# A change to a kernel

A Trainium2 kernel in raw Bass. Each change is traced through the code before it is run; then its result is given, and at the end why.

## The inputs

From the reference program:

~~~python
D_MODEL = 1024
BATCH = 1
SEQ = 1024
DEPTH = 2
N_MIXERS = 2
EXPAND = 2
D_INNER = EXPAND * D_MODEL
HEAD_SIZE = 64
N_HEADS = D_INNER // HEAD_SIZE
LORA_DECAY = 64
LORA_A = 64
LORA_V = 32
N_LERP = 6
CONV_WIDTH = 3
N_RWKV = (DEPTH + 1) // 2
N_CONV = DEPTH // 2
RMS_EPS = 1e-6
GN_EPS = 64e-5
L2_EPS = 1e-12
DEPTH_2 = 1
D_MIX = D_MODEL
ATT_HEADS = 8
ATT_HEAD_DIM = 64
ATT_WIDTH = ATT_HEADS * ATT_HEAD_DIM
KV_LATENT = 128
IDX_HEADS = 8
IDX_DIM = 32
TOPK_MAX = 256
Q_BLOCK = 128
SSM_WIDTH = D_MIX - ATT_WIDTH
GROUP_CH = 16
N_GROUPS = SSM_WIDTH // GROUP_CH
STATE = 64
DT_MIN = 0.001
DT_MAX = 0.1
LN_EPS = 1e-5
DEEPNORM_ALPHA = (2 * DEPTH_2) ** 0.25
DEEPNORM_BETA = (8 * DEPTH_2) ** -0.25
SPLITS = (ATT_WIDTH, KV_LATENT, IDX_HEADS * IDX_DIM, IDX_DIM, IDX_HEADS, ATT_WIDTH, SSM_WIDTH, SSM_WIDTH)
D_IN = sum(SPLITS)
_drawn_inputs = setup_inputs
def setup_inputs(seed=0):
    out = dict(first_inputs(seed))
    for name, value in second_inputs(seed + 1).items():
        if name != "x":
            out[name + "_2"] = value
    return out
def setup_inputs(seed=0):
    import zlib
    import numpy as np
    out = dict(_drawn_inputs(seed))
    spreads = {}
    factors = {'a_w1': 4.399,
     'a_w2': 4.371,
     'a_lnw': 4.951,
     'a_lnb': 4.961,
     'b_norm': 2.926,
     'final_norm': 2.872,
     'kv_norm_g_2': 8.0,
     'w_uk_2': 3.329,
     'w_uv_2': 2.762,
     'log_dt_2': 64.0,
     'a_re_2': 64.0,
     'a_im_2': 64.0,
     'b_re_2': 64.0,
     'b_im_2': 64.0,
     'c_re_2': 64.0,
     'c_im_2': 64.0,
     'b_glu_2': 64.0,
     'ln_b_2': 5.699}
    for name, (base, spread) in spreads.items():
        noise = np.random.default_rng([zlib.crc32(name.encode()), seed]).standard_normal(out[name].shape)
        drawn = base * np.exp(spread * noise) if base else spread * noise
        out[name] = __import__('jax').numpy.asarray(drawn.astype(out[name].dtype))
    for name, factor in factors.items():
        out[name] = (out[name] * factor).astype(out[name].dtype)
    return out
~~~

## The kernel

This version passes the check below. Parts that the changes do not touch are left out, as marked.

~~~python
import math
from contextlib import ExitStack
import concourse.bass as bass
from concourse import mybir
F32 = mybir.dt.float32
F32R = mybir.dt.float32r
ACT = mybir.ActivationFunctionType
ALU = mybir.AluOpType
P = 128
SEQ = 1024
D = 1024
DI = 2048
ND = D // P
NF = DI // P
HEAD = 64
HALF = 512
NHALF = SEQ // HALF
CH = 64
NCH = 4
PASS = NCH * CH
NPASS = HALF // PASS
CONV = 3
# ... lines 23 to 36 left out
def build_constants(nc, sb, block, s, scratch, base):
# ... lines 38 to 44 left out
    def _(pool):
        count = [0]
# ... lines 47 to 50 left out
        def select(t, compare, base, pattern, mult, fill, blocks=None):
# ... lines 52 to 84 left out
        step(nc.gpsimd.tensor_tensor(work[:, :], k["b32"][:, :], k["b64"][:, :], ALU.subtract))
# ... lines 86 to 91 left out
def rwkv_block(nc, d, yd, base):
    with ExitStack() as ctx:
        def sb(name, shape, dt=F32):
            return ctx.enter_context(nc.sbuf_tensor("a_" + name, shape, dt))
        s = Semaphores(nc, "a_")
        bank = [ctx.enter_context(nc.psum_tensor(f"a_bank{i}", [P, HALF], F32)) for i in range(8)]
        VEC = ("a_w0", "a_a0", "a_kk", "a_ka", "a_rk", "a_lnw", "a_lnb")
        W0, A0, KK, KA, RK, LNW, LNB, HW0, HA0, OMKA = range(10)
        NVEC = 10
# ... lines 101 to 113 stand in the diff
            flat = scr[:, taken[0]:taken[0] + n]
            taken[0] += n
# ... lines 116 to 123 left out
            pair[i]["AR"] = part(NCH, 2, CH)
            pair[i]["pc"] = sb(f"p{i}_pc", [P, NVEC])
# ... lines 126 to 132 stand in the diff
        iv1, iv2, pr12 = (sb(n, [P, 2, NCH, CH]) for n in ("iv_1", "iv_2", "pr_12"))
        iv = {"S1": iv1[:, 0, :, :], "E1": iv1[:, 1, :, :], "S2": iv2[:, 0, :, :], "E2": iv2[:, 1, :, :], "X": sb("iv_X", [P, NCH, CH])}
# ... lines 135 to 149 left out
        w_in = d["a_w_in"][0].rearrange("j (k q) n -> j q k n", q=P)
        with nc.Block() as block:
            k = build_constants(nc, sb, block, s, [ends[:, 1, i * P:(i + 1) * P] for i in range(4)], base)
            @block.sync
            def _(sp):
                for i, n in enumerate(VEC):
                    src = d[n][0] if n != "a_rk" else d[n][0].rearrange("h n -> (h n)")
                    sp.dma_start(rows1[i * NF:(i + 1) * NF, :], src.rearrange("(r c) -> r c", c=P)).then_inc(s["rows"], 16)
                sp.dma_start(rows2[0:ND, :], d["a_norm"][0].rearrange("(r c) -> r c", c=P)).then_inc(s["rows"], 16)
                sp.dma_start(rows2[ND:7 * ND, :], d["a_mu"][0].rearrange("j (r c) -> (j r) c", c=P)).then_inc(s["rows"], 16)
                sp.dma_start(lwa1[:, :, w_rows], d["a_w1"][0].rearrange("(k q) n -> q k n", q=P)).then_inc(s["lora1"], 16)
                sp.dma_start(lwa1[:, :, a_rows], d["a_a1"][0].rearrange("(k q) n -> q k n", q=P)).then_inc(s["lora1"], 16)
# ... lines 162 to 169 left out
            def _(v):
                first = [("bd", 1), ("gs", 1), ("Yout", 1), ("tail", 2), ("Sc", 1), ("py", 1), ("prs", 1), ("var", 1)]
                first = [(s[name], count) for name, count in first]
                for i, (sem, count) in enumerate(first):
                    nc.vector.memset(iv["X"][:, 0, i:i + 1], 0.0).then_inc(sem, count)
# ... lines 175 to 177 left out
                nc.vector.memset(S4[:, 0, :], 0.0).then_inc(s["prk"], 1)
                nc.vector.memset(S4[:, 1, :], 0.0).then_inc(s["pv"], 1)
# ... lines 180 to 182 left out
                v.wait_ge(s["cols"], 1)
# ... lines 184 to 187 left out
                for cols, j in ((w_rows, 1), (a_rows, 4)):
                    nc.vector.tensor_tensor(lwa1m[:, :, cols], lwa1[:, :, cols], dcols[:, 1 + j, :].unsqueeze(2).to_broadcast([P, ND, LORA]), ALU.mult).then_inc(s["lora1m"], 1)
                v.wait_ge(s["lora1m"], 2)
                nc.vector.tensor_tensor(lwa1[:, :, :], lwa1[:, :, :], lwa1m[:, :, :], ALU.subtract)
# ... lines 192 to 195 left out
            def _(act):
                act.wait_ge(s["const"], 1)
                nc.scalar.activation(t["y"][:, 0:1], k["ident"][:, 0:1], ACT.Copy).then_inc(s["bonus_out"], 1)
        BLOCKS = [(slice(g * 32, (g + 1) * 32), slice(g % 2 * 32, g % 2 * 32 + 32)) for g in range(4)]
        HEADS = [slice(i * HEAD, (i + 1) * HEAD) for i in range(2)]
        NPS = SEQ // PASS
        STEPS = NPS * NF
        def steps(first, step):
# ... lines 204 to 209 stand in the diff
        with nc.Block() as block:
            @block.sync
            def _(sp):
                def store(n):
                    sp.wait_ge(s["tail"], n + 3)
# ... lines 215 to 239 stand in the diff
            @block.tensor
            def _(pe):
                mm, ident = nc.tensor.matmul, k["ident"]
                def turn_x(ps, i, bk):
                    pe.wait_ge(s["xsc"], ps + 1)
                    for c in (2 * i, 2 * i + 1):
                        for b in range(PASS // P):
                            o = c % 2 * PASS + b * P
                            r = nc.tensor.transpose(bank[bk][:, o:o + P], xtok[:, b, c * P:(c + 1) * P], ident[:, :])
                    r.then_inc(s["xT"], 1)
                def low_in(ps, lo, hi, bk=0):
                    for c in range(lo, hi):
                        pe.wait_ge(s["hTe"], ps * ND + c + 1)
                        mm(bank[bk][:, 0:PASS], lwa1[:, c, :], hT[:, c, 1:PASS + 1], start=(c == 0), stop=False)
                        r = mm(bank[bk][:, 0:PASS], lwa1m[:, c, :], hT[:, c, 0:PASS], start=False, stop=(c == ND - 1))
                    if hi == ND:
                        r.then_inc(s["lwa"], 1)
                def by_head(o, lhs, src):
                    for rows in HEADS:
                        r = mm(o[rows, :], lhs[rows, 0:HEAD], src[rows, :], start=True, stop=True)
# ... lines 260 to 266 stand in the diff
                    if m >= 2:
# ... lines 268 to 301 stand in the diff
                    there = m + 1
# ... lines 303 to 308 left out
                def normed(n):
                    there, copied, rates = n + 1, n + 2, min(n + 2, STEPS)
                    pe.wait_ge(s["ta"], rates)
                    pe.wait_ge(s["diag"], there)
                    pe.wait_ge(s["Yout"], copied)
                    for c in range(NCH):
                        for rows in HEADS:
                            r = mm(bank[6][rows, c * CH:(c + 1) * CH], t["y"][rows, c * CH:(c + 1) * CH], dg[rows, c, :], start=True, stop=True)
                    r.then_inc(s["prs"], 1)
                def scores(e, c):
                    for rows in HEADS:
                        r = mm(bank[3][rows, c * 2 * CH:(c + 1) * 2 * CH], e["B"][rows, c, :], e["AR"][rows, c, :, :].rearrange("p w t -> p (w t)"), start=True, stop=True)
                    for rows in HEADS:
                        o = mm(bank[4][rows, c * CH:(c + 1) * CH], e["AR"][rows, c, 0, :], e["B"][rows, c, :], start=True, stop=True)
# ... lines 323 to 325 left out
                def first(m):
# ... lines 327 to 341 stand in the diff
                    for c in range(NCH):
                        scores(e, c)
                def step(n, par, p, m, before):
                    bdt, e2 = pair[par], pair[1 - par]
                    ready = n + 1
                    def quad(bk, lhs, rhs, wide=CH, at=0):
                        for c in range(NCH):
                            for rows in HEADS:
                                r = mm(bank[bk][rows, at + c * wide:at + (c + 1) * wide], lhs[rows, c, :], rhs[rows, c, :], start=True, stop=True)
                        return r
                    def turn(bk, src, at=0, by=k["diag"]):
                        for c in range(NCH):
                            for rows in HEADS:
                                r = mm(bank[bk][rows, at + c * CH:at + (c + 1) * CH], src[rows, c, :], by[rows, :], start=True, stop=True)
# ... lines 356 to 366 left out
                    def corner(bk, lhs, rhs, inner):
                        for c in range(NCH):
                            for hd in range(2):
                                up, low = (slice(hd * HEAD + i * 32, hd * HEAD + (i + 1) * 32) for i in range(2))
                                src, left = (low, slice(0, 32)) if inner else (up, slice(0, 32))
# ... lines 372 to 393 left out
                    prep, at = prepared(n)
# ... lines 395 to 469 left out
                    if m is not None:
                        unit = m + 2
# ... lines 472 to 505 left out
            def _(act):
                a = nc.scalar.activation
                def squares(ps):
                    act.wait_ge(s["xtok"], 16 * ps + 16)
                    for b in range(PASS // P):
# ... lines 511 to 513 left out
                        a(junk, xtok[:, b, :], ACT.Square, accum_out=col2["sum"][:, b:b + 1]).then_inc(s["x2"], 1)
                def turned_x(ps, i, bk):
                    act.wait_ge(s["xT"], ps * (ND // 2) + i + 1)
                    act.wait_ge(s["hcol"], ps + 1)
                    for c in (2 * i, 2 * i + 1):
                        o = c % 2 * PASS
                        a(hT[:, c, 1:PASS + 1], bank[bk][:, o:o + PASS], ACT.Copy, scale=dcols[:, 0, c:c + 1]).then_inc(s["hTe"], 1)
                def low_out(ps, bk=0):
                    act.wait_ge(s["lwa"], ps + 1)
                    if ps:
                        act.wait_ge(s["pwa"], ps * NF)
                    a(hwa[a_rows, :], bank[bk][a_rows, 0:PASS], ACT.Copy)
                    a(hwa[w_rows, :], bank[bk][w_rows, 0:PASS], ACT.Tanh).then_inc(s["hwa"], 1)
                def rates(m, e):
                    act.wait_ge(s["pwa"], m + 1)
                    act.wait_ge(s["pc"], m + 1)
                    act.wait_ge(s["bd"], m + 1)
                    a(t["sg"][:, :], bank[0][:, 0:PASS], ACT.Tanh, bias=e["pc"][:, HW0:HW0 + 1], scale=0.5).then_inc(s["tw"], 1)
                    a(t["as"][:, :], bank[6][:, 0:PASS], ACT.Tanh, bias=e["pc"][:, HA0:HA0 + 1], scale=0.5).then_inc(s["ta"], 1)
                def decays(m, e):
                    act.wait_ge(s["Lp"], m + 1)
                    a(t["eLp"][:, :], t["eLp"][:, :], ACT.Exp, scale=-DECAY)
                    a(e["eL"][:, :], t["Ls"][:, :], ACT.Exp, scale=-DECAY)
                    a(t["eN"][:, :], t["Ls"][:, :], ACT.Exp, scale=DECAY).then_inc(s["eLN"], 1)
                def keys(m, e):
                    act.wait_ge(s["pk"], m + 1)
                    a(t["ksq"][:, :], bank[1][:, 0:PASS], ACT.Square, scale=e["pc"][:, KK:KK + 1]).then_inc(s["ksq"], 1)
                    a(t["kk"][:, :], bank[1][:, 0:PASS], ACT.Copy, scale=e["pc"][:, KK:KK + 1]).then_inc(s["kr"], 1)
                def vals(m, e):
                    act.wait_ge(s["pv"], m + 2)
                    act.wait_ge(s["bv"], m + 1)
                    a(e["v"][:, :], bank[1][:, 0:PASS], ACT.Copy).then_inc(s["vcp"], 1)
# ... lines 546 to 551 stand in the diff
                    a(e["gs"][:, :], bank[2][:, 0:PASS], ACT.Tanh, scale=0.5).then_inc(s["tg"], 1)
                def first(m):
                    e = pair[m % 2]
# ... lines 555 to 567 stand in the diff
                        return a(tile[:, :, :].rearrange("p a b -> p (a b)"), bank[bk][:, 0:PASS], ACT.Copy, scale=scale).then_inc(s[done], 1)
                    def four(bk):
# ... lines 570 to 580 stand in the diff
                    act.wait_ge(s["X1"], ready)
# ... lines 582 to 587 stand in the diff
                        keys(m, e)
                    act.wait_ge(s["pZY"], 2 * n + 1)
# ... lines 590 to 593 left out
                    a(iv["Z"][:, :, CH // 2:], four(4)[:, :, CH // 2:], ACT.Copy).then_inc(s["Zc"], 1)
                    act.wait_ge(s["pZY"], 2 * n + 2)
                    a(iv["Y"][:, :, 0:CH // 2], four(3)[:, :, 0:CH // 2], ACT.Copy).then_inc(s["ZY"], 1)
                    act.wait_ge(s["pW0"], ready)
                    copy(pr["W0"], 7, "W0c")
# ... lines 599 to 613 stand in the diff
                    act.wait_ge(s["prs"], n + 1)
                    act.wait_ge(s["var"], n + 1)
                    for c in range(NCH):
                        cols = slice(c * CH, (c + 1) * CH)
                        o = a(t["ysq"][:, cols], bank[2][:, cols], ACT.Square, accum_out=col4["sum"][:, c:c + 1])
                    o.then_inc(s["ysq"], 1)
                    a(t["y"][:, :], bank[2][:, 0:PASS], ACT.Copy).then_inc(s["Yout"], 1)
# ... lines 621 to 637 stand in the diff
                def first(m):
# ... lines 639 to 645 stand in the diff
                def step(n, par, p, m, before):
                    prep, at = prepared(n)
                    if before is not None:
# ... lines 649 to 659 stand in the diff
            @block.vector
            def _(v):
                tt, ts, stt = nc.vector.tensor_tensor, nc.vector.tensor_scalar, nc.vector.scalar_tensor_tensor
                def x_scales(ps):
                    v.wait_ge(s["x2"], (ps + 1) * (PASS // P))
                    ts(col2["var"][:, :], col2["sum"][:, :], 1.0 / D, RMS_EPS, ALU.mult, ALU.add).then_inc(s["xvar"], 1)
                    if ps:
                        v.wait_ge(s["lwa"], ps)
                        nc.vector.tensor_copy(hT[:, :, 0], hT[:, :, PASS]).then_inc(s["hcol"], 1)
                    else:
                        nc.vector.memset(hT[:, :, 0], 0.0).then_inc(s["hcol"], 1)
                def x_scaled(ps):
                    v.wait_ge(s["xrs"], ps + 1)
# ... lines 673 to 685 stand in the diff
                    v.wait_ge(s["tw"], m + 1)
                    ts(t["sg"][:, :], t["sg"][:, :], 0.5, 0.5, ALU.mult, ALU.add).then_inc(s["sgw"], 1)
# ... lines 688 to 692 left out
                    tt(t["eLp"][:, :], t["Ls"][:, :], t["sg"][:, :], ALU.subtract).then_inc(s["Lp"], 1)
# ... lines 694 to 700 left out
                def keys(m, e):
                    v.wait_ge(s["kf"], m + 1)
                    v.wait_ge(s["kr"], m + 1)
                    tt(t["k2"][:, :], bank[1][:, 0:PASS], t["k2"][:, :], ALU.mult).then_inc(s["k2"], 1)
                    tt(t["as"][:, :], t["as"][:, :], t["kk"][:, :], ALU.mult).then_inc(s["ka"], 1)
                    v.wait_ge(s["eLN"], m + 1)
                    side_by_side(e, 0, t["kk"], t["eLp"])
                    v.wait_ge(s["ka"], m + 1)
                    tt(t["as"][:, :], t["as"][:, :], t["eN"][:, :], ALU.mult).then_inc(s["kan"], 1)
                    v.wait_ge(s["k2"], m + 1)
                    by_chunk(e["K"], t["k2"], t["eN"])
                def bonus_keys(m, e):
                    v.wait_ge(s["prk"], m + 2)
                    stt(e["bon"][:, :], bank[0][:, 0:PASS], e["pc"][:, RK:RK + 1], t["k2"][:, :], ALU.mult, ALU.mult).then_inc(s["rkp"], 1)
# ... lines 715 to 724 left out
                def gate(m, e):
                    v.wait_ge(s["tg"], m + 1)
                    ts(e["gs"][:, :], e["gs"][:, :], 0.5, 0.5, ALU.mult, ALU.add).then_inc(s["sgg"], 1)
                    v.wait_ge(s["sgg"], m + 1)
                    tt(e["gs"][:, :], bank[2][:, 0:PASS], e["gs"][:, :], ALU.mult).then_inc(s["gs"], 1)
                def first(m):
                    e = pair[m % 2]
# ... lines 732 to 740 stand in the diff
                    unit_keys(m, e)
# ... lines 742 to 747 stand in the diff
                        ts(col4["var"][:, :], col4["sum"][:, :], 1.0 / HEAD, GN_EPS, ALU.mult, ALU.add).then_inc(s["var"], 1)
# ... lines 749 to 776 left out
                    def masked_heads(tile, bk, w, mask):
                        src = bank[bk][:, :].rearrange("p (c w t) -> p c w t", c=NCH, w=2)
# ... lines 779 to 785 left out
                    if prepared(n)[1] == 9:
                        x_scales(prepared(n)[0])
# ... lines 788 to 795 left out
                    if before is not None:
# ... lines 797 to 802 stand in the diff
                    add_to_x("X4", "pX4", "X2")
# ... lines 804 to 817 stand in the diff
                    add_to_x("X32", "pX32", "X8")
# ... lines 819 to 822 left out
                    for hd in range(2):
                        low = slice(hd * HEAD + 32, (hd + 1) * HEAD)
                        o = nc.vector.memset(iv["X"][low, :, 0:32], 0.0)
                    o.then_inc(s["X_zero"], 1)
                    v.wait_ge(s["pTT"], ready)
                    for hd in range(2):
                        up = slice(hd * HEAD, hd * HEAD + 32)
                        o = nc.vector.tensor_copy(iv["X"][up, :, 32:CH], four(3)[up, :, 32:CH])
# ... lines 831 to 838 stand in the diff
                    v.wait_ge(s["Sload"], ready)
# ... lines 840 to 845 left out
                    for c in range(NCH):
                        v.wait_ge(s["pS"], n * NCH + c + 1)
# ... lines 848 to 853 stand in the diff
                        tail(n, e)
                steps(first, step)
        s.give_back()
def mix_block(nc, d, yd, xT, rs, base):
    with ExitStack() as ctx:
        def sb(name, shape, dt=F32):
            return ctx.enter_context(nc.sbuf_tensor("m_" + name, shape, dt))
        s = Semaphores(nc, "m_")
        bank = [ctx.enter_context(nc.psum_tensor(f"m_bank{i}", [P, HALF], F32)) for i in range(4)]
# ... lines 863 to 865 left out
        wR, wL = ([sb(f"{n}{i}", [P, ND, P], F32R) for i in range(2)] for n in ("wR", "wL"))
# ... lines 867 to 876 left out
        def low(l, x, rounded):
            return nc.vector.tensor_tensor(l, x, rounded.bitcast(F32), ALU.subtract)
        with nc.Block() as block:
# ... lines 880 to 931 left out
            def _(act):
                def rounded(t):
# ... lines 934 to 958 left out
            def _(v):
                def low_out(t):
                    v.wait_ge(s["wR"], t + 1)
                    if t >= 2:
                        v.wait_ge(s["stage"], t - 1)
                    low(wL[t % 2][:, :, :], w[t % 2][:, :, :], wR[t % 2][:, :, :]).then_inc(s["wL"], 1)
# ... lines 965 to 985 left out
def conv_block(nc, d, xT, rs, base):
    with ExitStack() as ctx:
        def sb(name, shape, dt=F32):
            return ctx.enter_context(nc.sbuf_tensor("b_" + name, shape, dt))
        s = Semaphores(nc, "b_")
        bank = [ctx.enter_context(nc.psum_tensor(f"b_bank{i}", [P, HALF], F32)) for i in range(6)]
# ... lines 992 to 995 left out
        wR, wL = sb("wR", [P, 4, ND, P], F32R), sb("wL", [P, 4, ND, P], F32R)
# ... lines 997 to 1004 left out
        cols = sb("cols", [P, 2 * ND + CONV * NF])
# ... lines 1006 to 1009 left out
        w_in = d["b_w_in"][0].rearrange("(k q) n -> q k n", q=P)
# ... lines 1011 to 1017 left out
        def low(eng, l, x, rounded):
            return eng.tensor_tensor(l, x, rounded.bitcast(F32), ALU.subtract)
# ... lines 1020 to 1038 left out
        with nc.Block() as block:
# ... lines 1040 to 1082 left out
            def _(act):
# ... lines 1084 to 1087 left out
                def round_weights(h, f, i):
                    act.wait_ge(s[f"w{i}"], f * 16 + (16 * h * NF + 16))
                    act.wait_ge(s[f"p{i}"], f + (h * NF + 1))
                    act.wait_ge(s["pout"], h * ND + 2)
                    nc.scalar.activation(wR[:, i, :, :], w[:, i, :, :], ACT.Copy).then_inc(s[f"wR{i}"], 1)
# ... lines 1093 to 1143 left out
            def _(v):
                tt, ts, stt = nc.vector.tensor_tensor, nc.vector.tensor_scalar, nc.vector.scalar_tensor_tensor
# ... lines 1146 to 1160 left out
                def low_weights(h, f, i):
                    v.wait_ge(s[f"wR{i}"], f + (h * NF + 1))
                    low(nc.vector, wL[:, i, :, :], w[:, i, :, :], wR[:, i, :, :]).then_inc(s[f"wL{i}"], 1)
# ... lines 1164 to 1198 left out
                def low_out(h, j, i):
                    v.wait_ge(s["woR"], h * ND + j * 2 + i + 1)
                    low(nc.vector, woL[i], wo[i], woR[i]).then_inc(s["woL"], 1)
# ... lines 1202 to 1230 left out
GRP, STATES, GCH = 32, 64, 16
# ... lines 1232 to 1242 left out
SSM = 512
# ... lines 1244 to 1251 left out
        self.eng, self.sem, self.n = eng, sem, 0
# ... lines 1253 to 1256 left out
def s5_block(nc, d, xT, base, mixed, latent, gate_a):
    w_in = d["w_in_2"][0].rearrange("(k q) n -> q k n", q=P)
    with ExitStack() as outer:
        y2 = outer.enter_context(nc.sbuf_tensor("s_y2", [P, SUB, SSM], F32))
        with ExitStack() as ctx:
            def sb(name, shape, dt=F32):
                return ctx.enter_context(nc.sbuf_tensor("s_" + name, shape, dt))
# ... lines 1264 to 1275 left out
            def sp1(name, shape):
                return sub.enter_context(nc.sbuf_tensor("s_" + name, shape, F32))
# ... lines 1278 to 1286 left out
            tmp = sp1("tmp", [P, GRP * GCH])
            dr = sp1("dr", [GRP, GCH])
            dg = sp1("dg", [GCH, GRP])
            with nc.Block() as block:
# ... lines 1291 to 1343 left out
                def _(v):
                    ch = Chain(v, s["v"])
                    tt, ts, stt = nc.vector.tensor_tensor, nc.vector.tensor_scalar, nc.vector.scalar_tensor_tensor
# ... lines 1347 to 1422 left out
            with nc.Block() as block:
# ... lines 1424 to 1433 left out
                def _(pe):
                    def project(gb, i, lo, hi):
                        if lo == 0:
                            pe.wait_ge(s[f"wp{i}"], gb * 16 + 16)
                            pe.wait_ge(s["proj_out"], gb * len(PROJ) + i + 1)
                        for n in range(lo, hi):
                            c, hf = divmod(n, NHALF)
                            t = slice(hf * HALF, (hf + 1) * HALF)
                            m = nc.tensor.matmul(proj[:, t], wp[i][:, c, :], xT[:, c, t], start=(c == 0), stop=(c == ND - 1))
                        if hi == STEPS:
                            m.then_inc(s["proj"], 1)
                    STEPS = ND * NHALF
# ... lines 1446 to 1508 left out
                def _(v):
                    tt, ts, stt = nc.vector.tensor_tensor, nc.vector.tensor_scalar, nc.vector.scalar_tensor_tensor
# ... lines 1511 to 1556 left out
        with ExitStack() as ctx:
            def sb(name, shape, dt=F32):
                return ctx.enter_context(nc.sbuf_tensor("g_" + name, shape, dt))
            s = Semaphores(nc, "g_")
            bank = [ctx.enter_context(nc.psum_tensor(f"g_bank{i}", [P, SEQ], F32)) for i in range(4)]
            NE = SSM // P
            yT = sb("yT", [P, NE, SEQ])
            wg = sb("wg", [P, NE, 2 * SSM])
# ... lines 1565 to 1571 left out
            with nc.Block() as block:
# ... lines 1573 to 1578 left out
                def _(pe):
                    def gate(e, steps):
                        for n in steps:
                            k, hf = divmod(n, NHALF)
                            t = slice(hf * HALF, (hf + 1) * HALF)
                            m = nc.tensor.matmul(bank[2 + e % 2][:, t], ws[:, k, e * P:(e + 1) * P], xT[:, k, t], start=(k == 0), stop=(k == ND - 1))
                        if steps[-1] == ND * NHALF - 1:
                            m.then_inc(s["p2"], 1)
# ... lines 1587 to 1634 left out
                def _(v):
                    tt, ts, stt = nc.vector.tensor_tensor, nc.vector.tensor_scalar, nc.vector.scalar_tensor_tensor
# ... lines 1637 to 1663 left out
def attention_block(nc, d, xT, base, mixed, latent, gaT):
    with ExitStack() as ctx:
        def sb(name, shape, dt=F32):
            return ctx.enter_context(nc.sbuf_tensor("t_" + name, shape, dt))
# ... lines 1668 to 1679 left out
        with ExitStack() as sub:
            def sb2(name, shape, dt=F32):
                return sub.enter_context(nc.sbuf_tensor("tp_" + name, shape, dt))
# ... lines 1683 to 1688 left out
            with nc.Block() as block:
# ... lines 1690 to 1741 left out
                def _(v):
                    tt, ts, stt = nc.vector.tensor_tensor, nc.vector.tensor_scalar, nc.vector.scalar_tensor_tensor
# ... lines 1744 to 1759 left out
        with ExitStack() as sub:
            def sb3(name, shape, dt=F32):
                return sub.enter_context(nc.sbuf_tensor("tb_" + name, shape, dt))
# ... lines 1763 to 1775 left out
            def keys(b):
                return (b + 1) * P
            def pieces(n):
                return [slice(a, min(a + HALF, n)) for a in range(0, n, HALF)]
            with nc.Block() as block:
                @block.tensor
                def _(pe):
# ... lines 1783 to 1789 left out
                    def index(k):
                        b, h = divmod(k, IH)
                        pe.wait_ge(s["pT"], k + 1)
                        rows = slice((h % 4) * IDIM, (h % 4 + 1) * IDIM)
                        for t in pieces(keys(b + B0)):
                            m = nc.tensor.matmul(tp[:, t], qiT[rows, h // 4, (b + B0) * P:(b + B0 + 1) * P], kiT[rows, t], start=True, stop=True)
                        m.then_inc(s["logit"], 1)
# ... lines 1797 to 1880 left out
                def _(pool):
                    def index(k):
                        b, h = divmod(k, IH)
                        logits, total = rl[k % 2][:, 0:keys(b + B0)], score[b % 2][:, 0:keys(b + B0)]
                        pool.wait_ge(s["wrl"], k + 1)
                        if h == 0:
                            if b >= B0:
                                pool.wait_ge(s["chosen"], b - B0 + 1)
                            nc.gpsimd.tensor_copy(total, logits).then_inc(s["isum"], 1)
                        else:
                            pool.wait_ge(s["isum"], k)
                            nc.gpsimd.tensor_tensor(total, total, logits, ALU.add).then_inc(s["isum"], 1)
# ... lines 1893 to 1909 left out
                def _(v):
                    tt, ts, stt = nc.vector.tensor_tensor, nc.vector.tensor_scalar, nc.vector.scalar_tensor_tensor
# ... lines 1912 to 1941 left out
                    def gate(b):
                        v.wait_ge(s["attT"], b + 1)
                        tt(mixed[:, 0:NQ, b * P:(b + 1) * P], po[1][:, :].rearrange("p (j t) -> p j t", t=P), gaT[:, :, b * P:(b + 1) * P], ALU.mult).then_inc(s["mixed"], 1)
# ... lines 1945 to 1960 left out
def output_block(nc, d, xT, base, mixed, out):
    with ExitStack() as ctx:
        def sb(name, shape, dt=F32):
            return ctx.enter_context(nc.sbuf_tensor("o_" + name, shape, dt))
        s = Semaphores(nc, "o_")
        bank = [ctx.enter_context(nc.psum_tensor(f"o_bank{i}", [P, D], F32)) for i in range(2)]
# ... lines 1967 to 1972 left out
        with nc.Block() as block:
# ... lines 1974 to 2014 left out
            def _(v):
                tt, ts, stt = nc.vector.tensor_tensor, nc.vector.tensor_scalar, nc.vector.scalar_tensor_tensor
# ... lines 2017 to 2031 left out
def rwkv_conv_hybrid_program(nc, d, out):
    yd = nc.dram_tensor("rwkv_out", (DI, SEQ), F32, kind="Internal").ap()
    with ExitStack() as ctx:
        base = {n: ctx.enter_context(nc.sbuf_tensor("base_" + n, [P, P], F32)) for n in ("ident", "ones")}
        rwkv_block(nc, d, yd, base)
        xT = ctx.enter_context(nc.sbuf_tensor("xT", [P, ND, SEQ], F32))
        with nc.sbuf_tensor("rs", [P, SEQ], F32) as rs:
# ... lines 2039 to 2064 left out
~~~

## The check

Each version is built for the chip and then run in the instruction-level simulator with its race detector on. The run must end, and the outputs must be finite and agree with the reference within bounds. A version can fail by a data race, a semaphore race, a deadlock, NaN or inf, wrong values, a read of memory that it has not written, or a refusal by the build. The simulator fills memory that was never written with NaN and refuses most reads of bytes that still belong to an earlier tile.

## Change 1, to the kernel above

~~~diff
--- before.py
+++ after.py
@@ -101,13 +101,14 @@
         pcols = sb("pcols", [P, NVEC, NF])
         dcols = sb("dcols", [P, 7, ND])
         hT = sb("hT", [P, ND, PASS + 1])
-        lerps = sb("lerps", [P, 2, 4, ND, PASS])
-        lerp = [{n: lerps[:, b, i, :, :] for i, n in enumerate("rkvg")} for b in range(2)]
-        wt = sb("wt", [P, 4, ND, P])
+        lerpR, lerpL = ({n: sb(f"lerp{x}_{n}", [P, ND, PASS], F32R) for n in "krgv"} for x in "RL")
+        wR, wL = ({n: sb(f"w{x}_{n}", [P, ND, P], F32R) for n in "krgv"} for x in "RL")
+        tmp = [sb(f"tmp{i}", [P, 2, PASS]) for i in range(3)]
+        wt = {n: sb(f"wt_{n}", [P, ND, P]) for n in "krgv"}
         lwa2 = sb("lwa2", [2 * LORA, P])
         hwa = sb("hwa", [2 * LORA, PASS])
         w_rows, a_rows = slice(0, LORA), slice(LORA, 2 * LORA)
-        scr = sb("scr", [P, 2 * 2 * NF * P])
+        scr = sb("scr", [P, 31 * PASS])
         taken = [0]
         def part(*shape):
             n = math.prod(shape)
@@ -126,7 +127,7 @@
         trs = part(4, NCH, CH)
         tr = {n: trs[:, i, :, :] for i, n in enumerate("ABVK")}
         xtok = sb("xtok", [P, PASS // P, D])
-        xx = [sb(f"xx{i}", [P, PASS]) for i in range(2)]
+        xx = xtok[:, :, :].rearrange("p a b -> p (a b)").rearrange("p (c n) -> p c n", n=PASS)
         ybuf = [sb(f"ybuf{i}", [P, PASS]) for i in range(2)]
         col2 = {n: sb("c2_" + n, [P, PASS // P]) for n in ("sum", "var", "rstd")}
         sc = {n: sb("sc_" + n, [P, NCH, CH]) for n in ("Arb", "Aak", "Ark", "M32", "M64")}
@@ -204,6 +205,14 @@
             first(0)
             for n in range(STEPS):
                 step(n, n % 2, n % NF, n + 1 if n + 1 < STEPS else None, n - 1 if n else None)
+        LERPS = "krgv"
+        MU = {"r": 0, "k": 2, "v": 3, "g": 5}
+        W_IN = {"r": 0, "k": 1, "v": 2, "g": 3}
+        UNITS = len(LERPS) * ND // 2
+        def unit(ps, name, i):
+            return ps * UNITS + LERPS.index(name) * (ND // 2) + i
+        def free(name, ps):
+            return {"k": ("pk", ps * NF), "r": ("prk", ps * NF + 1), "g": ("pg", ps * NF + 1), "v": ("pv", ps * NF + 1)}[name]
         def prepared(n):
             ps, p = n // NF + 1, n % NF
             return (ps, p) if ps < NPS else (None, None)
@@ -215,25 +224,25 @@
                     sp.dma_start(yd[n % NF * P:(n % NF + 1) * P, n // NF * PASS:(n // NF + 1) * PASS], ybuf[n % 2][:, :]).then_inc(s[f"yst{n % 2}"], 16)
                 def load_x(ps):
                     if ps:
-                        sp.wait_ge(s["xT"], ps * ND // 2)
+                        sp.wait_ge(s["tmp"], ps * UNITS)
                     sp.dma_start(xtok[:, :, :], x_tok[ps]).then_inc(s["xtok"], 16)
                 load_x(0)
                 for m in range(STEPS):
                     cols = slice(m % NF * P, (m % NF + 1) * P)
-                    sp.wait_ge(s["prk"], m + 1)
-                    sp.dma_start(lwa2[w_rows, :], d["a_w2"][0][:, cols]).then_inc(s["wk"], 16)
-                    sp.dma_start(lwa2[a_rows, :], d["a_a2"][0][:, cols]).then_inc(s["wk"], 16)
-                    sp.dma_start(wt[:, 1, :, :], w_in[1][:, :, cols]).then_inc(s["wk"], 16)
-                    sp.dma_start(wt[:, 0, :, :], w_in[0][:, :, cols]).then_inc(s["wr"], 16)
-                    if m >= 3:
-                        store(m - 3)
-                    if m % NF == 3 and m // NF + 1 < NPS:
+                    for i, name in enumerate(LERPS):
+                        if m:
+                            sp.wait_ge(s["wL"], (m - 1) * len(LERPS) + i + 1)
+                        sp.dma_start(wt[name][:, :, :], w_in[W_IN[name]][:, :, cols]).then_inc(s["w" + name], 16)
+                        if i == 0:
+                            if m:
+                                sp.wait_ge(s["pwa"], m)
+                            sp.dma_start(lwa2[w_rows, :], d["a_w2"][0][:, cols]).then_inc(s["low"], 16)
+                            sp.dma_start(lwa2[a_rows, :], d["a_a2"][0][:, cols]).then_inc(s["low"], 16)
+                    if m >= 4:
+                        store(m - 4)
+                    if m % NF == 4 and m // NF + 1 < NPS:
                         load_x(m // NF + 1)
-                    sp.wait_ge(s["pg"], m + 1)
-                    sp.dma_start(wt[:, 3, :, :], w_in[3][:, :, cols]).then_inc(s["wg"], 16)
-                    sp.wait_ge(s["pv"], m + 1)
-                    sp.dma_start(wt[:, 2, :, :], w_in[2][:, :, cols]).then_inc(s["wv"], 16)
-                for n in range(STEPS - 3, STEPS):
+                for n in range(STEPS - 4, STEPS):
                     store(n)
                 for i in range(2):
                     sp.wait_ge(s[f"yst{i}"], 16 * (STEPS // 2))
@@ -260,7 +269,7 @@
                     return r
                 turned = [ND // 2]
                 def low_rank(m):
-                    pe.wait_ge(s["wk"], (m + 1) * 48)
+                    pe.wait_ge(s["low"], (m + 1) * 32)
                     pe.wait_ge(s["bdR"], m + 1)
                     pe.wait_ge(s["hwa"], m // NF + 1)
                     pe.wait_ge(s["hTe"], 2 * turned[0])
@@ -268,34 +277,36 @@
                         pe.wait_ge(s["H"], m - 1)
                     mm(bank[0][:, 0:PASS], lwa2[w_rows, :], hwa[w_rows, :], start=True, stop=True)
                     mm(bank[6][:, 0:PASS], lwa2[a_rows, :], hwa[a_rows, :], start=True, stop=True).then_inc(s["pwa"], 1)
-                def project(o, j, src, lo, hi):
+                def project(o, m, name, lo, hi):
+                    if lo == 0:
+                        pe.wait_ge(s["wL"], m * len(LERPS) + LERPS.index(name) + 1)
+                    if m % NF == 0:
+                        pe.wait_ge(s["lo"], unit(m // NF, name, (hi + 1) // 2 - 1) + 1)
                     for c in range(lo, hi):
-                        r = mm(o, wt[:, j, c, :], src[:, c, :], start=(c == 0), stop=(c == ND - 1))
+                        mm(o, wR[name][:, c, :], lerpR[name][:, c, :], start=(c == 0), stop=False)
+                        mm(o, wR[name][:, c, :], lerpL[name][:, c, :], start=False, stop=False)
+                        r = mm(o, wL[name][:, c, :], lerpR[name][:, c, :], start=False, stop=(c == ND - 1))
                     return r
                 def keys(m, lo, hi):
-                    pe.wait_ge(s["lerps"], m // NF * ND + hi if m == 0 else (m // NF + 1) * ND)
-                    r = project(bank[1][:, 0:PASS], 1, lerp[m // NF % 2]["k"], lo, hi)
+                    r = project(bank[1][:, 0:PASS], m, "k", lo, hi)
                     if hi == ND:
                         r.then_inc(s["pk"], 1)
                 def receptance(m, lo, hi):
                     if lo == 0:
-                        pe.wait_ge(s["wr"], (m + 1) * 16)
                         pe.wait_ge(s["ta"], m + 1)
-                    r = project(bank[0][:, 0:PASS], 0, lerp[m // NF % 2]["r"], lo, hi)
+                    r = project(bank[0][:, 0:PASS], m, "r", lo, hi)
                     if hi == ND:
                         r.then_inc(s["prk"], 1)
                 def gate(m, lo, hi):
                     if lo == 0:
-                        pe.wait_ge(s["wg"], (m + 1) * 16)
                         pe.wait_ge(s["gs"], m + 1)
-                    r = project(bank[2][:, 0:PASS], 3, lerp[m // NF % 2]["g"], lo, hi)
+                    r = project(bank[2][:, 0:PASS], m, "g", lo, hi)
                     if hi == ND:
                         r.then_inc(s["pg"], 1)
                 def vals(m, lo, hi):
                     if lo == 0:
-                        pe.wait_ge(s["wv"], (m + 1) * 16)
                         pe.wait_ge(s["k2"], m + 1)
-                    r = project(bank[1][:, 0:PASS], 2, lerp[m // NF % 2]["v"], lo, hi)
+                    r = project(bank[1][:, 0:PASS], m, "v", lo, hi)
                     if hi == ND:
                         r.then_inc(s["pv"], 1)
                 def key_norm(m):
@@ -327,15 +338,16 @@
                     e = pair[m % 2]
                     for i in range(ND // 2):
                         turn_x(0, i, 2 + i)
-                    pe.wait_ge(s["wk"], 48)
                     low_in(0, 0, ND, 6)
-                    for c in range(ND):
-                        keys(m, c, c + 1)
+                    for c in range(0, ND, 2):
+                        keys(m, c, c + 2)
                     low_rank(m)
-                    pe.wait_ge(s["lerps"], ND)
-                    gate(m, 0, ND)
-                    receptance(m, 0, ND)
-                    vals(m, 0, ND)
+                    for c in range(0, ND, 2):
+                        receptance(m, c, c + 2)
+                    for c in range(0, ND, 2):
+                        gate(m, c, c + 2)
+                    for c in range(0, ND, 2):
+                        vals(m, c, c + 2)
                     key_norm(m)
                     bonus_sum(m, e)
                     pe.wait_ge(s["bd"], m + 2)
@@ -546,6 +558,18 @@
                 def bonus(m, e):
                     act.wait_ge(s["pbon"], m + 1)
                     a(e["bon"][:, :], bank[5][:, 0:PASS], ACT.Copy).then_inc(s["bonus_out"], 1)
+                def round_weights(m, names=LERPS):
+                    for name in names:
+                        act.wait_ge(s["w" + name], 16 * (m + 1))
+                        sem, count = free(name, 0)
+                        act.wait_ge(s[sem], count + m)
+                        a(wR[name][:, :, :], wt[name][:, :, :], ACT.Copy).then_inc(s["wR"], 1)
+                def round_lerp(ps, name, i):
+                    n = unit(ps, name, i)
+                    act.wait_ge(s["tmp"], n + 1)
+                    sem, count = free(name, ps)
+                    act.wait_ge(s[sem], count)
+                    a(lerpR[name][:, 2 * i:2 * i + 2, :], tmp[n % 3][:, :, :], ACT.Copy).then_inc(s["hi"], 1)
                 def gate(m, e):
                     act.wait_ge(s["pg"], m + 2)
                     act.wait_ge(s["tail"], m + 1)
@@ -555,13 +579,20 @@
                     squares(0)
                     for i in range(ND // 2):
                         turned_x(0, i, 2 + i)
-                    low_out(0, 6)
-                    rates(m, e)
-                    decays(m, e)
+                    for name in LERPS:
+                        for i in range(ND // 2):
+                            if i == 0:
+                                round_weights(m, name)
+                            round_lerp(0, name, i)
+                        if name == "k":
+                            low_out(0, 6)
+                            rates(m, e)
+                            decays(m, e)
                     keys(m, e)
                     gate(m, e)
                     vals(m, e)
                     bonus(m, e)
+                    round_weights(m + 1)
                 def step(n, par, p, m, before):
                     e = pair[1 - par]
                     def copy(tile, bk, done, scale=1.0):
@@ -570,11 +601,17 @@
                         return bank[bk][:, 0:PASS].rearrange("p (c n) -> p c n", n=CH)
                     def copy_two(tiles, bk, done, scale=1.0):
                         return a(tiles[:, :, :, :].rearrange("p w a b -> p (w a b)"), bank[bk][:, :], ACT.Copy, scale=scale).then_inc(s[done], 1)
+                    def lerps(at_step, *units):
+                        if prep and at == at_step:
+                            for name, i in units:
+                                round_lerp(prep, name, i)
+                    prep, at = prepared(n)
                     ready = n + 1
                     act.wait_ge(s["trAB"], ready)
                     copy_two(trs[:, 0:2, :, :], 7, "trAB_out")
                     if m is not None:
                         rates(m, e)
+                    lerps(15, ("r", 2), ("r", 3), ("g", 0))
                     act.wait_ge(s["pE2"], ready)
                     copy_two(iv2, 2, "S2E2")
                     act.wait_ge(s["pE4"], ready)
@@ -582,6 +619,7 @@
                     copy_two(iv1, 7, "S4E4")
                     if m is not None:
                         decays(m, e)
+                    lerps(15, ("g", 1), ("g", 2), ("g", 3))
                     act.wait_ge(s["pE8"], ready)
                     copy(iv["E2"], 2, "E8")
                     if m is not None:
@@ -599,15 +637,19 @@
                     if m is not None:
                         bonus(m, e)
                         gate(m, e)
+                    lerps(14, ("k", 0), ("k", 1), ("k", 2))
+                    lerps(15, ("v", 0), ("v", 1), ("v", 2), ("v", 3))
                     act.wait_ge(s["pP12"], ready)
                     copy_two(pr12, 4, "P12", scale=-1.0)
-                    prep, at = prepared(n)
+                    lerps(14, ("k", 3), ("r", 0), ("r", 1))
                     if prep and 9 <= at <= 12:
                         turned_x(prep, at - 9, 0)
                     if prep and at == 8:
                         squares(prep)
                     if m is not None:
                         vals(m, e)
+                        if m + 1 < STEPS:
+                            round_weights(m + 1)
                     if prep and at == 14:
                         low_out(prep)
                     act.wait_ge(s["py"], n + 2)
@@ -621,17 +663,26 @@
                 steps(first, step)
             @block.gpsimd
             def _(pool):
+                def low(l, x, rounded):
+                    return nc.gpsimd.tensor_tensor(l, x, rounded.bitcast(F32), ALU.subtract)
                 def bonus(m, e):
                     pool.wait_ge(s["vcp"], m + 1)
                     pool.wait_ge(s["bv"], m + 1)
                     pool.wait_ge(s["bonus_out"], m + 2)
                     nc.gpsimd.tensor_tensor(e["bon"][:, :], e["bon"][:, :], e["v"][:, :], ALU.mult).then_inc(s["bv"], 1)
+                def low_weights(m, names=LERPS):
+                    for name in names:
+                        pool.wait_ge(s["wR"], m * len(LERPS) + LERPS.index(name) + 1)
+                        low(wL[name][:, :, :], wt[name][:, :, :], wR[name][:, :, :]).then_inc(s["wL"], 1)
+                def low_lerp(ps, name, i):
+                    n = unit(ps, name, i)
+                    pool.wait_ge(s["hi"], n + 1)
+                    pair_of = slice(2 * i, 2 * i + 2)
+                    low(lerpL[name][:, pair_of, :], tmp[n % 3][:, :, :], lerpR[name][:, pair_of, :]).then_inc(s["lo"], 1)
                 def shift(ps, c):
-                    n = ps * ND + c
-                    pool.wait_ge(s["hTe"], n + 1)
-                    if n >= 2:
-                        pool.wait_ge(s["lerps"], n - 1)
-                    nc.gpsimd.tensor_tensor(xx[c % 2][:, :], hT[:, c, 0:PASS], hT[:, c, 1:PASS + 1], ALU.subtract).then_inc(s["xx"], 1)
+                    pool.wait_ge(s["hTe"], ps * ND + c + 1)
+                    pool.wait_ge(s["xT"], (ps + 1) * (ND // 2))
+                    nc.gpsimd.tensor_tensor(xx[:, c, :], hT[:, c, 0:PASS], hT[:, c, 1:PASS + 1], ALU.subtract).then_inc(s["xx"], 1)
                 def x_root(ps):
                     pool.wait_ge(s["xvar"], ps + 1)
                     nc.gpsimd.tensor_tensor(col2["rstd"][:, :], col2["var"][:, :], k["minus_half"][:, :].to_broadcast([P, PASS // P]), ALU.pow).then_inc(s["xrs"], 1)
@@ -639,7 +690,12 @@
                     x_root(0)
                     for c in range(ND):
                         shift(0, c)
+                    for name in LERPS:
+                        low_weights(m, name)
+                        for i in range(ND // 2):
+                            low_lerp(0, name, i)
                     bonus(m, pair[m % 2])
+                    low_weights(m + 1)
                 def root(n):
                     pool.wait_ge(s["var"], n + 2)
                     nc.gpsimd.tensor_tensor(col4["rstd"][:, :], col4["var"][:, :], k["minus_half"][:, :].to_broadcast([P, NCH]), ALU.pow).then_inc(s["rstd"], 1)
@@ -649,11 +705,22 @@
                         root(n - 1)
                     if prep and at == 9:
                         x_root(prep)
-                    if prep and 10 <= at <= 13:
-                        shift(prep, 2 * (at - 10))
-                        shift(prep, 2 * (at - 10) + 1)
+                    if prep and at == 15:
+                        for name, i in (("r", 2), ("r", 3), ("g", 0), ("g", 1), ("g", 2), ("g", 3)):
+                            low_lerp(prep, name, i)
                     if m is not None:
                         bonus(m, pair[1 - par])
+                        if prep and at == 14:
+                            for name, i in (("k", 0), ("k", 1), ("k", 2), ("k", 3), ("r", 0), ("r", 1)):
+                                low_lerp(prep, name, i)
+                        if prep and at == 15:
+                            for i in range(ND // 2):
+                                low_lerp(prep, "v", i)
+                        if m + 1 < STEPS:
+                            low_weights(m + 1)
+                        if prep and at == 13:
+                            for c in range(ND):
+                                shift(prep, c)
                     else:
                         root(n)
                 steps(first, step)
@@ -673,13 +740,16 @@
                     for b in range(PASS // P):
                         o = ts(xtok[:, b, :], xtok[:, b, :], col2["rstd"][:, b:b + 1], None, ALU.mult)
                     o.then_inc(s["xsc"], 1)
-                def lerped(ps, c):
-                    v.wait_ge(s["xx"], ps * ND + c + 1)
-                    if ps >= 2:
-                        v.wait_ge(s["pv"], (ps - 1) * NF + 1)
-                    for name, j in (("r", 0), ("k", 2), ("v", 3), ("g", 5)):
-                        o = stt(lerp[ps % 2][name][:, c, :], xx[c % 2][:, :], dcols[:, 1 + j, c:c + 1], hT[:, c, 1:PASS + 1], ALU.mult, ALU.add)
-                    o.then_inc(s["lerps"], 1)
+                def lerped(ps, *units):
+                    for name, i in units:
+                        n = unit(ps, name, i)
+                        v.wait_ge(s["xx"], ps * ND + 2 * i + 2)
+                        if n >= 3:
+                            v.wait_ge(s["lo"], n - 2)
+                        for c in (2 * i, 2 * i + 1):
+                            mu = dcols[:, 1 + MU[name], c:c + 1]
+                            o = stt(tmp[n % 3][:, c % 2, :], xx[:, c, :], mu, hT[:, c, 1:PASS + 1], ALU.mult, ALU.add)
+                        o.then_inc(s["tmp"], 1)
                 def columns(m, e, p):
                     ts(e["pc"][:, :], pcols[:, :, p], 1.0, None, ALU.mult).then_inc(s["pc"], 1)
                 def rates(m, e):
@@ -732,9 +802,9 @@
                     x_scales(0)
                     x_scaled(0)
                     columns(m, e, m % NF)
-                    for c in range(ND):
-                        lerped(0, c)
+                    lerped(0, *((LERPS[0], i) for i in range(ND // 2)))
                     rates(m, e)
+                    lerped(0, *((name, i) for name in LERPS[1:] for i in range(ND // 2)))
                     keys(m, e)
                     bonus_keys(m, e)
                     clamp(m)
@@ -742,6 +812,7 @@
                     gate(m, e)
                 def step(n, par, p, m, before):
                     ready = n + 1
+                    prep, at = prepared(n)
                     e, e2 = pair[par], pair[1 - par]
                     def spread(n):
                         v.wait_ge(s["ysq"], n + 1)
@@ -797,6 +868,8 @@
                         scales(n - 1)
                     if m is not None:
                         columns(m, e2, m % NF)
+                    if prep and at == 15:
+                        lerped(prep, ("g", 1), ("g", 2), ("g", 3))
                     add_to_x("X2", "pX2", "X1")
                     if m is not None:
                         rates(m, e2)
@@ -804,14 +877,15 @@
                     if before is not None:
                         tail(n - 1, e2)
                     add_to_x("X8", "pX8", "X4")
-                    prep, at = prepared(n)
                     if prep and at == 9:
                         x_scaled(prep)
-                    if prep and 10 <= at <= 13:
-                        lerped(prep, 2 * (at - 10))
                     if m is not None:
                         keys(m, e2)
                         bonus_keys(m, e2)
+                    if prep and at == 14:
+                        lerped(prep, ("k", 0), ("k", 1), ("k", 2))
+                    if prep and at == 15:
+                        lerped(prep, ("v", 0), ("v", 1), ("v", 2), ("v", 3))
                     v.wait_ge(s["Sc"], n * NCH + 1)
                     v.wait_ge(s["py"], n + 1)
                     ts(S4[:, 0, :], S_all[:, p, :], 1.0, None, ALU.mult).then_inc(s["Sload"], 1)
@@ -831,8 +905,8 @@
                     o.then_inc(s["TT"], 1)
                     if m is not None:
                         gate(m, e2)
-                    if prep and 10 <= at <= 13:
-                        lerped(prep, 2 * (at - 10) + 1)
+                    if prep and at == 14:
+                        lerped(prep, ("k", 3), ("r", 0), ("r", 1))
                     def ends():
                         return e["eL"][:, CH - 1:PASS:CH].unsqueeze(2).to_broadcast([P, NCH, CH])
                     v.wait_ge(s["pG"], ready)
@@ -848,6 +922,8 @@
                         stt(S4[:, c + 1, :], bank[7][:, c * CH:(c + 1) * CH], e["eL"][:, (c + 1) * CH - 1:(c + 1) * CH], pr["H"][:, c, :], ALU.mult, ALU.add).then_inc(s["Sc"], 1)
                     v.wait_ge(s["Sc"], (n + 1) * NCH + 1)
                     ts(S_all[:, p, :], S4[:, NCH, :], 1.0, None, ALU.mult).then_inc(s["Ssave"], 1)
+                    if prep and at == 14:
+                        lerped(prep, ("r", 2), ("r", 3), ("g", 0))
                     if m is None:
                         spread(n)
                         scales(n)
~~~

### Trace

1. The diff, in order.
 - Buffers: `lerps` (2 sets) becomes single `lerpR`/`lerpL` in F32R. New `wR`/`wL` and three `tmp` slots; `wt` becomes a dict. `scr` goes to 31*PASS, and `xx` becomes a view of `xtok`.
 - Helpers: `LERPS`, `MU`, `W_IN`, `UNITS`, `unit`, `free`.
 - SP: loads wait on `wL`, low-rank loads wait on `pwa`, `load_x` waits on `tmp`, stores lag by 4.
 - PE: `low` replaces `wk` in `low_rank`; `project` issues three matmuls per chunk and waits on `wL` and `lo`; `first` is reordered.
 - ACT: `round_weights`, `round_lerp`, and `lerps(14|15, ...)` in the step.
 - Pool: `low_weights`, `low_lerp`, all shifts at step 13.
 - Vector: `lerped` by unit, in steps 14 and 15.

2. Space, per partition. Old lerps are 2*4*8*256*4 = 65536 B; the new R and L are 8*8192 = 65536 B. `wR`+`wL` add 32768 and `tmp` adds 6144. `scr` falls from 32768 to 31744, and `xx` frees 2048. Growth is 35840 B. Several allocations are left out, so the total cannot be formed, nor can the sum of the `part` calls against 7936 elements.

3. Is the `xx` view safe? `xtok` holds 2*1024 = 8*256 elements, so the shape fits. `shift` waits `xT >= (ps+1)*4`, which covers every transpose read of `xtok`. The next load waits `tmp >= ps*16`, which covers every vector read of `xx`. Both directions are closed by those two lines.

4. Constants: P=128, NF=16, NPS=4, STEPS=64, UNITS=16. Units of pass ps are 16ps plus k 0-3, r 4-7, g 8-11, v 12-15. Vector order at at=14 is k0 k1 k2, k3 r0 r1, r2 r3 g0; at at=15 it is g1 g2 g3, v0-v3. ACT and Pool go through the same sequence, so the counts of `tmp`, `hi` and `lo` name the right units.

5. Weights in a plain step. ACT `round_weights(n+2)` in step n waits `pk >= n+2`, `prk >= n+3`, `pg >= n+3`, `pv >= n+3`. `vals(m)` just before already waited `pv >= m+2 = n+3`, and the others come from the same unit's work. SP's load for n+2 waits for `wL` of n+1, made by Pool in step n-1. PE needs `wL` of n+1 in step n. This chain moves forward. `wt` is reloaded only after `wL`, hence after both readers.

6. Low-rank weights. `lwa2` for m waits `pwa >= m`, the count after `low_rank(m-1)` read it, and PE waits `low >= 32(m+1)`. Two DMAs share the semaphore, but only the full 32 is awaited and the next pair cannot start before. That agrees with the rule of the Trainium skill's DMA page that only the full increment means landed data.

7. `first(0)`. Vector makes k0-k3; k3 (n=3) waits `lo >= 1`. Pool has done `low_weights(0,"k")` and goes straight to `low_lerp(0,"k",0)`, with `bonus` only after all units. ACT rounds k0 before k3. PE `keys` proceeds, `low_out` gives `hwa`, then rates. Later names interleave the same way, with `lerped` for r, g, v after vector rates. PE `vals` waits `k2 >= 1`, which vector `keys` gives after its lerps; those need only ACT and Pool. The prologue completes.

8. Step n=14, prep=1, m=15. At entry `tmp`, `hi` and `lo` are all 16. Vector, after `bonus_keys(15)`, runs units 16, 17, 18, whose waits are `lo >= 14, 15, 16`. All are met. `tmp` becomes 19.

9. Can unit 19 (k3) be made? It uses `tmp[19 % 3]` = slot 1, the slot of unit 16. Vector's line is `v.wait_ge(s["lo"], n - 2)`, so it needs `lo >= 17`. Only Pool's `low_lerp(1, "k", 0)` gives the 17th increment.

10. Where is Pool then? Its step runs `root(13)`, then `bonus(m, pair[1 - par])`, and only after it `if prep and at == 14: ... low_lerp`. `bonus(15)` starts with `pool.wait_ge(s["vcp"], m + 1)`, that is `vcp >= 16`. The 16th `vcp` comes from ACT `vals(15)`: calls 0 to 14 give 15. An unseen seed of `vcp` would let Pool multiply `e["v"]` before ACT writes it, so m+1 matches a zero start.

11. Where is ACT? In step 14 it runs `lerps(14, ("k",0), ("k",1), ("k",2))`, whose waits `tmp >= 17..19` and `pk >= 16` are met. Then comes `pP12`, `copy_two`, and `lerps(14, ("k",3), ("r",0), ("r",1))`, and `vals(m, e)` only afterwards. `round_lerp(1,"k",3)` waits `tmp >= 20`, which is vector's unit 19.

12. The ring is therefore closed. ACT at k3 waits for vector's unit 19. Vector waits for `lo` 17 from Pool. Pool waits for `vcp` 16 from ACT's `vals(15)`, which stands behind k3 in ACT's own stream. The Trainium skill's TensorE page calls ACT and DVE queues strict FIFO, so `vals` cannot overtake. No timing avoids this.

13. Does another engine supply any of the three counts? `lo` is incremented only in `low_lerp`, `tmp` only in `lerped`, `vcp` only in `vals` among the printed lines. Nothing breaks the ring.

14. Step 15 has the same shape. ACT runs v0-v3 before `vals(16)`, and v3 (unit 31) needs `lo >= 29`, which is v0 in Pool, after `bonus(16)`. It is not reached.

15. Remaining places. `low` on Pool reads SBUF only, which is legal for that engine. PSUM reuse of bank 2 in `first` is ordered by `lo`, through `tmp` and `xx`, back to `hTe`. `free` for r, g, v carries the one seed count, matching readers such as `prk, m + 2`. No earlier race appears in the printed lines.

16. Weighing: the ring in step 14 holds on every schedule and comes before any output check. The only rival is a build refusal for space, which cannot be added up here. The forecast is a hang, with ACT, vector and Pool stopped in the fifteenth step.

Verdict before the run: it deadlocks (chance of passing: 4 in 100).

### Result

The version deadlocked.

~~~text
DeadlockException: Deadlock detected!
simulate(): machine quiescent with 42 timeline(s) still parked — deadlock:
  core 0 I-34523: parked on SemWait { wait: SyncWait { sync_type: semaphore, id: 130, ant_name: Some("a_tmp"), wait_mode: sem_ge_imm, wait_value: Some(20), wait_reg: None }, receive_overhead_ns: 4 }
  core 0 I-37983: parked on SemWait { wait: SyncWait { sync_type: semaphore, id: 148, ant_name: Some("a_vcp"), wait_mode: sem_ge_imm, wait_value: Some(16), wait_reg: None }, receive_overhead_ns: 8 }
  core 0 I-40444: parked on SemWait { wait: SyncWait { sync_type: semaphore, id: 136, ant_name: Some("a_lo"), wait_mode: sem_ge_imm, wait_value: Some(17), wait_reg: None }, receive_overhead_ns: 7 }
  core 0 I-427: parked on SemWait { wait: SyncWait { sync_type: semaphore, id: 127, ant_name: Some("a_wL"), wait_mode: sem_ge_imm, wait_value: Some(65), wait_reg: None }, receive_overhead_ns: 0 }
  core 0 I-8775: parked on SemWait { wait: SyncWait { sync_type: semaphore, id: 184, ant_name: Some("a_G"), wait_mode: sem_ge_imm, wait_value: Some(15), wait_reg: None }, receive_overhead_ns: 29 }
[cut]
~~~

## Trying a fix

Steps 9 to 12 found this ring: `a_tmp` 20 is ACT rounding k3, `a_lo` 17 is vector making unit 19, and `a_vcp` 16 is Pool's `bonus(15)`. Step 14 names step 15's ring, cured alike; v3's wait could also block vector before `X32`.

~~~diff
--- before.py
+++ after.py
@@ -633,4 +633,5 @@
                     act.wait_ge(s["pZY"], 2 * n + 2)
                     a(iv["Y"][:, :, 0:CH // 2], four(3)[:, :, 0:CH // 2], ACT.Copy).then_inc(s["ZY"], 1)
+                    lerps(15, ("v", 0), ("v", 1), ("v", 2), ("v", 3))
                     act.wait_ge(s["pW0"], ready)
                     copy(pr["W0"], 7, "W0c")
@@ -639,5 +640,4 @@
                         gate(m, e)
                     lerps(14, ("k", 0), ("k", 1), ("k", 2))
-                    lerps(15, ("v", 0), ("v", 1), ("v", 2), ("v", 3))
                     act.wait_ge(s["pP12"], ready)
                     copy_two(pr12, 4, "P12", scale=-1.0)
@@ -710,5 +710,4 @@
                             low_lerp(prep, name, i)
                     if m is not None:
-                        bonus(m, pair[1 - par])
                         if prep and at == 14:
                             for name, i in (("k", 0), ("k", 1), ("k", 2), ("k", 3), ("r", 0), ("r", 1)):
@@ -717,4 +716,5 @@
                             for i in range(ND // 2):
                                 low_lerp(prep, "v", i)
+                        bonus(m, pair[1 - par])
                         if m + 1 < STEPS:
                             low_weights(m + 1)
@@ -886,9 +886,11 @@
                         lerped(prep, ("k", 0), ("k", 1), ("k", 2))
                     if prep and at == 15:
-                        lerped(prep, ("v", 0), ("v", 1), ("v", 2), ("v", 3))
+                        lerped(prep, ("v", 0), ("v", 1), ("v", 2))
                     v.wait_ge(s["Sc"], n * NCH + 1)
                     v.wait_ge(s["py"], n + 1)
                     ts(S4[:, 0, :], S_all[:, p, :], 1.0, None, ALU.mult).then_inc(s["Sload"], 1)
                     add_to_x("X32", "pX32", "X8")
+                    if prep and at == 15:
+                        lerped(prep, ("v", 3))
                     if m is not None:
                         clamp(m)
~~~

Pool now makes its low parts before it waits for `vcp`, so vector and ACT can finish units 19 to 21 and reach `vals`. In step 15, v0 to v2 need only `lo` 26 to 28, and v3 stands behind `X32`, with ACT's v units behind the second `pZY`. Unit order, counts and space stay. The main risk is PE's left-out order in step 15: `vals(16)` needs `lo` 32. A race there is also possible but less likely. Chance of passing: 70 in 100.

The patched version passed the check.

The run confirms that both rings are gone and that step 15's order works; it was not run on a chip. The patch cures the fault. In steps 14 and 15, and in the matching steps of the later passes that prepare another one, Pool's `bonus` now follows its low parts. Moving v3 and ACT's v units rests on a guess at left-out lines, untested alone. For step 14 only, letting ACT's `vals` precede its k3 would also break the printed ring, but that was not run and rests on PE's left-out order.

## Why change 1 failed

The deciding rule comes from the code: each engine meets its waits in program order, and no other printed line raises these counts. Before the change, Pool's `shift` calls stood ahead of `bonus`, and ACT had no lerp work in front of `vals`, so in no step did the lerp work wait for something that Pool gave only after that step's `bonus`. A chip would hang too (not run); the Trainium skill's page on debugging hangs names unsatisfiable semaphore waits as a cause.

The trace in hindsight. The forecast was right, and steps 9 to 12 decided it. Step 14's second ring recounts correctly: v3 is unit 31, and its `lo` 29 is v0, after `bonus(16)`; the patched version no longer has it. Step 14 did not ask whether v3's place on vector, ahead of `X32` and the `TT` increment, is itself blocked, and no run tested that place alone. Step 7 (prologue completes) and step 10 (`vcp` starts at zero) rested partly on left-out lines. The message settles both, as well as step 2's open space doubt, since the build went through.

To carry over. When work using a small ring of buffers is spread over several in-order engines, follow each unit that reuses a slot, and check that the slot's release does not stand behind a wait whose increment is queued behind work that needs that unit.
